# A change to a kernel

A Trainium2 kernel in Tile for eight cores. Each change is traced through the code before it is run; then its result is given, and at the end why.

## The inputs

From the reference program:

~~~python
D_MODEL = 1024
BATCH = 1
SEQ = 512
DEPTH = 2
GRID_W = 64
CTX_LEN = 256
FOUR_GROUPS = 4
FOUR_GC = D_MODEL // 8
FOUR_WIDTH = FOUR_GROUPS * FOUR_GC
NA_HEADS = 8
NA_HEAD_DIM = D_MODEL // 16
NA_WIDTH = NA_HEADS * NA_HEAD_DIM
NA_WIN_ROWS = 8
NA_WIN_COLS = 16
POOL_SIZES = (2, 4, 8, 16)
POOL_GC = D_MODEL // len(POOL_SIZES)
MLP_HIDDEN = 4 * D_MODEL
N_MOD = 6
RMS_EPS = 1e-6
N_EVEN = (DEPTH + 1) // 2
N_ODD = DEPTH // 2
kernel_name = "hybrid_fnet_natten_pool_dit_block"
_drawn_inputs = setup_float32
def setup_float32(seed: int = 0) -> dict:
    key = jax.random.key(0)
    ks = jax.random.split(key, 20)
    f32 = jnp.float32
    n = lambda k, s: jax.random.normal(k, s, f32)
    return {
        "x": n(ks[0], (BATCH, SEQ, D_MODEL)),
        "c": n(ks[1], (BATCH, D_MODEL)),
        "ctx": n(ks[2], (BATCH, CTX_LEN, D_MODEL)),
        "c_ctx": n(ks[3], (D_MODEL,)),
        "w_mod": n(ks[4], (DEPTH, D_MODEL, N_MOD * D_MODEL)) * D_MODEL ** -0.5,
        "b_mod": n(ks[5], (DEPTH, N_MOD * D_MODEL)) * 0.02,
        "norm1_g": 1.0 + 0.02 * n(ks[6], (DEPTH, D_MODEL)),
        "norm2_g": 1.0 + 0.02 * n(ks[7], (DEPTH, D_MODEL)),
        "w_in_even": n(ks[8], (N_EVEN, D_MODEL, FOUR_WIDTH + 3 * NA_WIDTH)) * D_MODEL ** -0.5,
        "w_four": n(ks[9], (N_EVEN, FOUR_GROUPS, FOUR_GC, FOUR_GC)) * FOUR_GC ** -0.5,
        "q_norm_g": 1.0 + 0.02 * n(ks[10], (N_EVEN, NA_HEAD_DIM)),
        "k_norm_g": 1.0 + 0.02 * n(ks[11], (N_EVEN, NA_HEAD_DIM)),
        "rpb": 0.1 * n(ks[12], (N_EVEN, NA_HEADS, 2 * NA_WIN_ROWS - 1, 2 * NA_WIN_COLS - 1)),
        "w_out_even": n(ks[13], (N_EVEN, FOUR_WIDTH + NA_WIDTH, D_MODEL)) * (FOUR_WIDTH + NA_WIDTH) ** -0.5,
        "w_pool": n(ks[14], (N_ODD, len(POOL_SIZES), POOL_GC, POOL_GC)) * POOL_GC ** -0.5,
        "pool_scale": 1.0 + 0.1 * n(ks[15], (N_ODD, D_MODEL)),
        "w_mlp1": n(ks[16], (DEPTH, D_MODEL, MLP_HIDDEN)) * D_MODEL ** -0.5,
        "w_mlp2": n(ks[17], (DEPTH, MLP_HIDDEN, D_MODEL)) * MLP_HIDDEN ** -0.5,
    }
def setup_float32(seed=0):
    import zlib
    import numpy as np
    out = dict(_drawn_inputs(seed))
    spreads = {}
    factors = {'norm1_g': 6.137, 'norm2_g': 2.75, 'q_norm_g': 8.0, 'k_norm_g': 8.0, 'rpb': 8.0}
    for name, (base, spread) in spreads.items():
        noise = np.random.default_rng([zlib.crc32(name.encode()), seed]).standard_normal(out[name].shape)
        drawn = base * np.exp(spread * noise) if base else spread * noise
        out[name] = __import__('jax').numpy.asarray(drawn.astype(out[name].dtype))
    for name, factor in factors.items():
        out[name] = (out[name] * factor).astype(out[name].dtype)
    return out
def setup_inputs():
    return {k: jnp.asarray(v).astype(jnp.bfloat16) for k, v in setup_float32(0).items()}
~~~

## The kernel

This version passes the check below. Parts that the changes do not touch are left out, as marked.

~~~python
import math
import numpy as np
import ml_dtypes
import concourse.bass as bass
from concourse import mybir
BF = mybir.dt.bfloat16
F32 = mybir.dt.float32
FH = mybir.dt.float16
AF = mybir.ActivationFunctionType
ALU = mybir.AluOpType
AX = mybir.AxisListType
GROUPS = [list(range(8))]
# ... lines 13 to 28 left out
def _tables():
# ... lines 30 to 37 left out
    cc = np.cos(angc) / math.sqrt(128.0)
    sc = -np.sin(angc) / math.sqrt(128.0)
    dftc = np.stack([cc, sc], 1)
    ident = np.eye(128)
# ... lines 42 to 48 left out
    pm = np.zeros((8, 80, 4, 64))
# ... lines 50 to 74 left out
def _body(tc, nc, ins, outs, tables, sb, dr, pp, pw):
# ... lines 76 to 79 left out
    V, A, PE, SP = nc.vector, nc.scalar, nc.tensor, nc.sync
    def T(name, shape, dt=BF, tag=None):
        return sb.tile(shape, dt, name=name, tag=tag or name)
    def PS(name, shape=(128, 512), dt=F32):
        return pp.tile(list(shape), dt, name=name, tag="ps")
    def gate(load, behind):
        tc.add_manual_dep(load.ins, behind.ins.name,
                          mybir.DependencyInfo(mybir.DependencyClass.Sync, mybir.DependencyReason.DATA), reason="load order")
# ... lines 88 to 91 left out
    wm = [T("wm0", [128, 6144], tag="wm0"), T("wm1", [128, 5120], tag="wm1")]
    A.dma_start(out=wm[0][:, 0:1024], in_=ins["w_mod"][0, :, 0:1024])
    A.dma_start(out=cc2[:, 0:1], in_=ins["c"].rearrange("a p -> p a"))
    A.dma_start(out=cc2[:, 1:2], in_=ins["c_ctx"].rearrange("(p a) -> p a", a=1))
    A.dma_start(out=xe[64:96, :], in_=ins["ctx"][0])
    SP.dma_start(out=xe[0:64, :], in_=ins["x"][0, bass.ds(pid * 64, 64), :])
    small = T("small", [128, 528])
    SP.dma_start(out=small[:, 0:144], in_=small_d[:, 0:144])
    SP.dma_start(out=wm[0][:, 1024:2048], in_=ins["w_mod"][0, :, 1024:2048])
# ... lines 101 to 103 left out
    rows = T("rows", [96, 128])
# ... lines 105 to 114 left out
        SP.dma_start(out=w_x[:, :, 128 + 64 * s:192 + 64 * s],
                     in_=win[:, bass.ds(pid * 64 + (512 + 512 * s), 64)].rearrange("(k p) f -> p k f", p=128))
    def load_f(h):
        wf = win[:, bass.ds(pid2 * 128, 128)].rearrange("(k p) f -> p k f", p=128)
        SP.dma_start(out=w_x[:, 4 * h:4 * h + 4, 0:128], in_=wf[:, 4 * h:4 * h + 4])
    load_f(0)
    ident = small[:, 0:128]
# ... lines 122 to 130 left out
    def warm(n, src=None):
        wps = wbank[0]
        src = wsrc[:] if src is None else src
        m = src.shape[-1]
        for _ in range(n):
            PE.matmul(wps[:, 0:m], lhsT=src[:, 0:128], rhs=src, start=True, stop=True)
# ... lines 137 to 139 left out
    PIECES = ((0, 0, 4), (0, 4, 4), (1, 0, 2), (1, 2, 2), (1, 4, 2), (1, 6, 2))
    sendM = [T(f"sendM0_{q}", [128, 8, n, 40], tag=f"sendM{q}") for q, (_, _, n) in enumerate(PIECES)]
    for s_, (h, _, _) in zip(sendM, PIECES):
        if h == 0:
            V.memset(s_[:, 7, :, 0:8], 0.0)
        else:
            V.memset(s_[:, 0, :, 32:40], 0.0)
# ... lines 147 to 153 left out
    class Exchanges:
        def __init__(self, cc):
            self.cc, self.n = cc, 0
        def send(self, recv, dst, src, **pattern):
            sem = self.cc.sems[self.n]
            self.n += 1
            inc = self.cc.remote_dma_broadcast_einops(dst, src, remote_sem=sem, **pattern)
            return sem, inc, recv
        def gather(self, recv, dst, src):
            return self.send(recv, dst, src, repeat="R p f -> S p R f")
        def scatter(self, recv, dst, src):
            return self.send(recv, dst, src, rearrange="R p S f -> S p R f")
        def wait(self, sent):
            self.cc.wait_inc(sent[0], sent[1], acquire=[sent[2]])
    def exchanges(recvs):
        return tc.collective(replica_groups=GROUPS, shared_outs=[r_[:] for r_ in recvs], sems=len(recvs))
# ... lines 170 to 174 left out
    A.activation(out=sg[:], in_=cc2[:], func=AF.Exp, scale=-1.0)
    V.tensor_scalar(out=sg[:], in0=sg[:], scalar1=1.0, scalar2=None, op0=ALU.add)
    V.reciprocal(out=sg[:], in_=sg[:])
    V.scalar_tensor_tensor(out=junk2[:], in0=xe[:, 512:1024], scalar=1.0, in1=xe[:, 512:1024], op0=ALU.mult,
                           op1=ALU.mult, accum_out=ssx[:, 1:2])
    V.tensor_tensor(out=sg[:], in0=sg[:], in1=cc2[:], op=ALU.mult)
    sc2 = T("sc2", [128, 4])
    V.tensor_copy(out=sc2[:, 0:2], in_=sg[:])
    V.tensor_tensor(out=sc2[:, 2:4], in0=sg[:], in1=sc2[:, 0:2], op=ALU.subtract)
    A.activation(out=junk[:], in_=xe[:, 0:512], func=AF.Square, accum_out=ssx[:, 0:1])
    V.tensor_tensor(out=rsx[:], in0=ssx[:, 0:1], in1=ssx[:, 1:2], op=ALU.add)
    A.activation(out=rsx[:], in_=rsx[:], func=AF.Ln, scale=1.0 / 1024, bias=1e-6)
    A.activation(out=rsx[:], in_=rsx[:], func=AF.Exp, scale=-0.5)
    V.tensor_copy(out=identh[:], in_=ident)
    warm(9)
    pflip = PS("pflip", [8, 248])
    PE.matmul(pflip[:], lhsT=flip, rhs=rpv[:], start=True, stop=True)
    A.activation(out=rpw[:].rearrange("r (d k) -> r d k", k=8)[:, 16:47, :],
                 in_=pflip[:].rearrange("r (k d) -> r d k", k=8), func=AF.Copy)
    psa = PS("psa", [128, 16, 4])
    for j in range(16):
        PE.matmul(psa[:, j, :], lhsT=wm[0][:, j * 128:(j + 1) * 128], rhs=sc2[:], start=True, stop=True)
    sendA = T("sendA", [128, 16, 2], F32)
    xn = T("xn", [96, 1024], FH)
    for q in range(2):
        V.tensor_scalar(out=xn[:, q * 512:(q + 1) * 512], in0=xe[:, q * 512:(q + 1) * 512], scalar1=rsx[:, 0:1],
                        scalar2=None, op0=ALU.mult)
    V.tensor_copy(out=sendA[:], in_=psa[:, :, 0:2])
    V.tensor_tensor(out=sendA[:], in0=sendA[:], in1=psa[:, :, 2:4], op=ALU.add)
    warm(1)
# ... lines 205 to 207 left out
    with exchanges([recvA, recvX[0], recvX[1], recvC]) as cc:
        ex = Exchanges(cc)
        a = ex.gather(recvA[:], recvA[:], sendA[:].rearrange("p a b -> p (a b)"))
        pxn = [PS(f"pxn{q}", [128, 4, 96], FH) for q in range(2)]
# ... lines 212 to 215 left out
        A.activation(out=sendX[0][:], in_=pxn[0][:, :, 0:64], func=AF.Copy)
        V.tensor_copy(out=sendX[1][:], in_=pxn[1][:, :, 0:64])
        A.activation(out=sendC[:, 0:4, :], in_=pxn[0][:, :, 64:96], func=AF.Copy)
        sent_x = V.tensor_copy(out=sendC[:, 4:8, :], in_=pxn[1][:, :, 64:96])
        xs = [ex.gather(d_[:], d_[:].rearrange("p r k t -> p r (k t)"), s_[:].rearrange("p k t -> p (k t)"))
              for d_, s_ in ((recvX[0], sendX[0]), (recvX[1], sendX[1]), (recvC, sendC))]
        for s_ in [a] + xs:
            ex.wait(s_)
    bcol = T("bcol", [128, 96], F32)
    pst = PS("pst", [128, 96], BF)
    PE.transpose(pst[:], rows[:], ident[0:96, 0:96])
    A.activation(out=bcol[:], in_=pst[:], func=AF.Copy)
    gcol = T("gcol", [128, 40], F32)
    pst1 = PS("pst1", [128, 16], BF)
    PE.transpose(pst1[:], gains[:], ident[0:16, 0:16])
    A.activation(out=gcol[:, 0:16], in_=pst1[:], func=AF.Copy)
    warm(11)
    scr = dr.tile([8, 504], BF, name="scr")
    SP.dma_start(out=scr[:], in_=rpw[:])
    modA = T("modA", [128, 32], F32)
    got_a = V.tensor_reduce(out=modA[:], in_=recvA[:].rearrange("p r f -> p f r"), axis=AX.X, op=ALU.add)
    s0 = scr[:]
    braw = T("braw", [128, 384])
    for hh in range(2):
        src = bass.AP(tensor=s0.tensor, offset=s0.offset + (15 - 8 * hh) * 8, ap=[[504, 8], [-8, 8], [1, 384]])
        load = SP.dma_start(out=braw[hh * 64:(hh + 1) * 64], in_=src)
        if hh == 0:
            gate(load, got_a)
    SP.dma_start(out=small[:, 144:528], in_=small_d[:, 144:528])
    load_f(1)
    wfo = T("wfo", [128, 64])
    SP.dma_start(out=wfo[:], in_=ins["w_four"][0, 0])
    dft = T("dft", [128, 4, 2, 256])
    SP.dma_start(out=dft[:].rearrange("p a b c -> p (a b c)"), in_=dft_d[:, :])
    w_o = T("w_o", [128, 8, 1024])
    def load_wo(h, half):
        wo = ins["w_out_even"][0][half * 512:(half + 1) * 512, h * 512:(h + 1) * 512]
        return SP.dma_start(out=w_o[half * 64:(half + 1) * 64, :, h * 512:(h + 1) * 512],
                            in_=wo.rearrange("(r p) d -> p r d", p=64))
    SP.dma_start(out=wm[0][:, 2048:3584], in_=ins["w_mod"][0, :, 2048:3584])
    SP.dma_start(out=wm[0][:, 3584:5120], in_=ins["w_mod"][0, :, 3584:5120])
    gains2 = T("gains2", [24, 128])
    SP.dma_start(out=gains2[0:16, :], in_=ins["norm2_g"].rearrange("l (k p) -> (l k) p", p=128))
    SP.dma_start(out=gains2[16:24, :], in_=ins["pool_scale"].rearrange("l (k p) -> (l k) p", p=128))
# ... lines 260 to 262 left out
    pl = SP.snap((pid * 64 + 504) % 512)
    pr = SP.snap((pid * 64 + 64) % 512)
    SP.dma_start(out=xr[8:72, :], in_=ins["x"][0, bass.ds(pid * 64, 64), :])
    SP.dma_start(out=xr[72:80, :], in_=ins["x"][0, bass.ds(pl, 8), :])
    SP.dma_start(out=xr[0:8, :], in_=ins["x"][0, bass.ds(pr, 8), :])
# ... lines 268 to 270 left out
    V.tensor_tensor(out=mA, in0=mA, in1=bcol[:, 0:16].unsqueeze(2).to_broadcast([128, 16, 2]), op=ALU.add)
    gsA = T("gsA", [128, 8, 2], F32)
    V.scalar_tensor_tensor(out=gsA[:], in0=mA[:, 8:16, :], scalar=1.0,
                           in1=gcol[:, 0:8].unsqueeze(2).to_broadcast([128, 8, 2]), op0=ALU.add, op1=ALU.mult)
# ... lines 275 to 277 left out
    def scale_wx(ks, c0, c1):
        for k in ks:
            V.tensor_scalar(out=wxh[:, k, c0:c1], in0=w_x[:, k, c0:c1], scalar1=gsA[:, k, 0:1], scalar2=None, op0=ALU.mult)
    scale_wx(range(4), 128, 320)
    V.tensor_copy(out=shA[:, :, :, 0], in_=mA[:, 0:8, :])
    V.tensor_tensor(out=shA[:, :, :, 1], in0=mA[:, 0:8, :], in1=shA[:, :, :, 0], op=ALU.subtract)
    scale_wx(range(4, 8), 128, 320)
    for k in range(8):
        A.activation(out=wch[:, k, :], in_=w_x[:, k, 192:320], func=AF.Copy, scale=gsA[:, k, 1:2])
# ... lines 287 to 302 left out
    pqk = [PS(f"pqk{h}", [128, 256]) for h in range(2)]
    hs = [slice(0, 256), slice(256, 512)]
    def proj(dst, cols, ks, h=None):
        for k in ks:
            r_ = xk(k) if h is None else xk(k)[:, 4 * h:4 * h + 4]
            PE.matmul(dst[:], lhsT=wxh[:, k, cols], rhs=r_, start=k == 0, stop=k == 7)
# ... lines 309 to 311 left out
    pbx = PS("pbx")
    def shift_bias(i, c0, m, s):
        for k in range(8):
            PE.matmul(pbx[0:m, 2 * i:2 * i + 2], lhsT=w_x[:, k, c0:c0 + m], rhs=shA[:, k, s, :], start=k == 0, stop=k == 7)
    def keep_bias(i, m=128):
        V.tensor_reduce(out=bx[0:m, i:i + 1], in_=pbx[0:m, 2 * i:2 * i + 2], axis=AX.X, op=ALU.add)
# ... lines 318 to 321 left out
    V.scalar_tensor_tensor(out=gqk[:], in0=qkg[:, 0:1], scalar=0.125, in1=qkg[:, 1:2], op0=ALU.mult, op1=ALU.mult)
# ... lines 323 to 327 left out
    pvx = PS("pvx", [64, 512])
    proj(pvx, slice(256, 320), range(1))
    for h in range(2):
        A.activation(out=sqq[:, hs[h]], in_=pqk[h][:], func=AF.Square, bias=bx[:, 0:1])
        V.tensor_scalar(out=qb[:, hs[h]], in0=pqk[h][0:64, :], scalar1=bx[0:64, 0:1], scalar2=gqk[:], op0=ALU.add,
                        op1=ALU.mult)
    for b in range(4):
        nc.gpsimd.tensor_tensor(
            out=bm[:, b, :].rearrange("p (g r i) -> p g r i", g=4, r=8),
            in0=braw[:, (128, 64, 64, 0)[b]:(384, 320, 320, 256)[b]].rearrange("p (g i r) -> p g r i", g=4, i=8),
            in1=maskc[:, b].unsqueeze(2).to_broadcast([128, 4, 8, 8]), op=ALU.add)
    v_all = T("v_all", [128, 8, 128])
    nc.gpsimd.memset(v_all[:, :, 0:64], 1.0)
    pss = [PS("pss0", [128, 256])]
    PE.matmul(pss[0][:], lhsT=blk[:], rhs=sqq[:, hs[0]], start=True, stop=True)
    pkc = PS("pkc", [128, 256])
    for k in range(8):
        PE.matmul(pkc[:], lhsT=wch[:, k, :], rhs=recvC[:, :, k, :], start=k == 0, stop=k == 7)
    pss.append(PS("pss1", [128, 256]))
    PE.matmul(pss[1][:], lhsT=blk[:], rhs=sqq[:, hs[1]], start=True, stop=True)
    def rsqrt(dst, src):
        A.activation(out=dst, in_=src, func=AF.Ln, scale=1.0 / 64, bias=1e-6)
        A.activation(out=dst, in_=dst, func=AF.Exp, scale=-0.5)
    def qk_out(h):
        V.tensor_tensor(out=qT[:, hs[h]], in0=qb[:, hs[h]], in1=rqk[0:64, hs[h]], op=ALU.mult)
        V.scalar_tensor_tensor(out=kT[:, hs[h]], in0=pqk[h][64:128, :], scalar=bx[64:128, 0:1], in1=rqk[64:128, hs[h]],
                               op0=ALU.add, op1=ALU.mult)
    rsqrt(rqk[:, hs[0]], pss[0][:])
    qk_out(0)
    A.activation(out=sqc[:], in_=pkc[0:64, :], func=AF.Square, bias=bx[0:64, 3:4])
# ... lines 358 to 362 left out
    V.tensor_scalar(out=vT[64:128, 0:256], in0=pkc[64:128, :], scalar1=bx[64:128, 3:4], scalar2=None, op0=ALU.add)
    proj(pvx, slice(256, 320), range(3, 8))
    qk_out(1)
    V.scalar_tensor_tensor(out=kcT[:], in0=pkc[0:64, :], scalar=bx[0:64, 3:4], in1=rkc[:], op0=ALU.add, op1=ALU.mult)
    A.activation(out=vT[0:64, :], in_=pvx[:], func=AF.Identity, bias=bx[0:64, 2:3])
# ... lines 368 to 370 left out
    V.tensor_copy(out=sgn[:], in_=sign)
# ... lines 372 to 374 left out
    def scores(b):
        g0 = WIN_G0[b]
        psS = PS(f"psS{b}")
        PE.matmul(psS[:, 0:256], lhsT=qT[:, b * 128:(b + 1) * 128], rhs=kT[:, g0 * 64:g0 * 64 + 256],
                  start=True, stop=False)
        PE.matmul(psS[:, 0:256], lhsT=ident, rhs=bm[:, b, :], start=False, stop=True)
        PE.matmul(psS[:, 256:512], lhsT=qT[:, b * 128:(b + 1) * 128], rhs=kcT[:], start=True, stop=True)
        return psS
    def soft(b, psS):
        V.tensor_reduce(out=mx[:, b:b + 1], in_=psS[:], axis=AX.X, op=ALU.max, negate=True)
        A.activation(out=P[b][:], in_=psS[:], func=AF.Exp, bias=mx[:, b:b + 1])
    def turn(b):
        pT = PS(f"pT{b}", [128, 4, 128], BF)
        if b in (0, 3):
            for j in range(2):
                PE.transpose(pT[:, j, :], P[b][:, j * 128:(j + 1) * 128], ident)
        else:
            PE.transpose(pT[64:128, 0, :], P[b][:, 0:64], ident)
            PE.transpose(pT[0:64, 0, :], P[b][:, 192:256], ident)
            PE.transpose(pT[:, 1, :], P[b][:, 64:192], ident)
        for j in range(2, 4):
            PE.transpose(pT[:, j, :], P[b][:, j * 128:(j + 1) * 128], ident)
        return pT
    def mix(po, b):
# ... lines 399 to 404 left out
        for i, (l_, r_) in enumerate(seq):
            PE.matmul(po[:, b % 2, :], lhsT=l_, rhs=PTs[b][:, r_, :], start=i == 0, stop=i == len(seq) - 1)
    rc = T("rc", [128, 4, 128], F32, tag="rqk")
    def divide(b, po):
        rv = rc[64:128, b:b + 2, :]
        A.activation(out=rv, in_=po[0:64], func=AF.Ln)
        A.activation(out=rv, in_=rv, func=AF.Exp, scale=-1.0)
        view = "p b (h r i) -> p r (b h) i"
        V.tensor_tensor(
            out=sendO[64:128, :, 8 + 16 * b:40 + 16 * b].rearrange("p r (h i) -> p r h i", i=8),
            in0=po[64:128].rearrange(view, h=2, r=8), in1=rv.rearrange(view, h=2, r=8), op=ALU.mult)
    def mods_part(l, m0, n, dst):
        psb = PS(f"psb{l}_{m0}", [128, n])
        c0 = m0 - 8 * l
        for j in range(n):
            PE.matmul(psb[:, j:j + 1], lhsT=wm[l][:, (c0 + j) * 128:(c0 + j + 1) * 128], rhs=sc2[:, 0:1],
                      start=True, stop=True)
        return A.activation(out=dst, in_=psb[:], func=AF.Copy)
    def mods_sum(recv, l, m0, n, name):
        mod = T(f"mod{name}", [128, n], F32)
        V.tensor_reduce(out=mod[:], in_=recv[:].rearrange("p r f -> p f r"), axis=AX.X, op=ALU.add)
        V.tensor_tensor(out=mod[:], in0=mod[:], in1=bcol[:, l * 48 + m0:l * 48 + m0 + n], op=ALU.add)
        return mod
    def gain(name, scale, g):
        t = T(name, [128, 8], F32)
        V.scalar_tensor_tensor(out=t[:], in0=scale, scalar=1.0, in1=g, op0=ALU.add, op1=ALU.mult)
# ... lines 431 to 439 left out
    pab = PS("pab", [128, 130])
# ... lines 441 to 443 left out
        PE.matmul(pab[:, 128:130], lhsT=w_x[:, k, 0:128], rhs=shA[:, k, 0, :], start=k == 0, stop=k == 7)
    V.tensor_reduce(out=bx[:, 1:2], in_=pab[:, 128:130], axis=AX.X, op=ALU.add)
    A.activation(out=ab[:], in_=pab[:, 0:128], func=AF.Copy)
    proj(pf, slice(0, 128), range(4))
    p3 = scores(3)
    soft(3, p3)
    proj(pf, slice(0, 128), range(4, 8))
    A.activation(out=fT[:], in_=pf[:], func=AF.Identity, bias=bx[:, 1:2])
    pv = PS("pv", [128, 4, 64], BF)
    pvc = PS("pvc", [128, 2, 64], BF)
    for b in range(4):
        PE.transpose(pv[:, b, :], vT[0:64, b * 128:(b + 1) * 128], ident[0:64, 0:64])
    for b in range(2):
        PE.transpose(pvc[:, b, :], vT[64:128, b * 128:(b + 1) * 128], ident[64:128, 64:128])
    A.activation(out=v_all[:, 0:4, 64:128], in_=pv[:], func=AF.Copy)
    V.tensor_copy(out=v_all[:, 4:6, 64:128], in_=pvc[:])
    t0 = turn(0)
    t1 = turn(1)
    V.tensor_copy(out=PTs[0][:], in_=t0[:])
    V.tensor_copy(out=PTs[1][:], in_=t1[:])
    V.tensor_copy(out=v_all[0:64, 6:8, 64:128], in_=v_all[0:64, 2:4, 64:128])
    V.tensor_copy(out=v_all[64:128, 6:8, 64:128], in_=v_all[64:128, 0:2, 64:128])
    pxa = [PS(f"pxa{h}", [128, 2, 2, 64]) for h in range(2)]
    for b in range(4):
        PE.matmul(pxa[b // 2][:, b % 2], lhsT=fT[:, b * 128:(b + 1) * 128], rhs=ab[:], start=True, stop=True)
    A.activation(out=xab[:, 0:2, :, 0:64], in_=pxa[0][:], func=AF.Copy)
    V.tensor_copy(out=xab[:, 2:4, :, 0:64], in_=pxa[1][:])
    o01 = PS("po01", [128, 2, 128])
    mix(o01, 0)
    mix(o01, 1)
    t2 = turn(2)
    t3 = turn(3)
    V.tensor_scalar(out=xab[:, :, :, 64:128], in0=xab[:, :, :, 0:64], scalar1=sgn[:], scalar2=None, op0=ALU.mult)
    V.tensor_copy(out=PTs[2][:], in_=t2[:])
    A.activation(out=PTs[3][:], in_=t3[:], func=AF.Copy)
    divide(0, o01)
    pfo = PS("pfo", [128, 256])
    def transform(bs):
        for b in bs:
            for s in range(2):
                PE.matmul(pfo[:], lhsT=xab[:, b, s, :], rhs=dft[:, b, s, :], start=(b == 0 and s == 0),
                          stop=(b == 3 and s == 1))
    transform((0, 1))
    o23 = PS("po23", [128, 2, 128])
    mix(o23, 2)
    mix(o23, 3)
    transform((2, 3))
    V.tensor_copy(out=sendO[0:64, 4:8, 8:72], in_=pfo[64:128, :].rearrange("p (s j) -> p s j", j=64))
    divide(2, o23)
    A.activation(out=sendO[0:64, 0:4, 8:72], in_=pfo[0:64, :].rearrange("p (s j) -> p s j", j=64), func=AF.Copy)
    mods_part(0, 16, 24, sendB[:])
    A.activation(out=sendO[:, 0:7, 0:8], in_=sendO[:, 1:8, 8:16], func=AF.Copy)
    sent_o = V.tensor_copy(out=sendO[:, 1:8, 72:80], in_=sendO[:, 0:7, 64:72])
    wbank[0] = pw.tile([128, 512], F32, name="wps2", tag="wps")
    recvB = T("recvB", [128, 8, 24], F32)
    recvO = T("recvO", [128, 8, 80])
    with exchanges([recvB, recvO]) as cc:
        ex = Exchanges(cc)
        b_ = ex.gather(recvB[:], recvB[:], sendB[:])
        o_ = ex.scatter(recvO[:], recvO[:], sendO[:])
        ex.wait(b_)
        ex.wait(o_)
    w1s_0 = T("w1s_0", [128, 8, 512], tag="w_x")
    w1s_1 = T("w1s_1", [128, 8, 512], tag="w_o")
    w1 = [T(f"w1_{l}", [128, 8, 512]) for l in range(2)]
    w2 = [T(f"w2_{l}", [128, 4, 1024]) for l in range(2)]
    w_p = T("w_p", [128, 8, 256])
    pm = T("pm", [80, 4, 64])
    def load_w1(l, h):
        src = ins["w_mlp1"][l].rearrange("(k p) f -> p k f", p=128)
        return SP.dma_start(out=w1[l][:, 4 * h:4 * h + 4], in_=src[:, 4 * h:4 * h + 4])
# ... lines 515 to 527 stand in the diff
    pxe = PS("pxe", [128, 8, 80], BF)
    for k in range(8):
        PE.transpose(pxe[:, k, :], xr[:, k * 128:(k + 1) * 128], ident[0:80, 0:80])
    xeT = T("xeT", [128, 8, 80])
    A.activation(out=xeT[:], in_=pxe[:], func=AF.Copy)
# ... lines 533 to 542 stand in the diff
                A.activation(out=dst[:, k, :], in_=w1[l][:, k, :], func=AF.Copy, scale=gs[:, k:k + 1])
            else:
                V.tensor_scalar(out=dst[:, k, :], in0=w1[l][:, k, :], scalar1=gs[:, k:k + 1], scalar2=None, op0=ALU.mult)
    h1 = T("h1", [128, 8, 80], F32)
    class Norm:
        def __init__(self, l, h, o):
            self.h = h[:, :, o:o + 64]
            self.sq = T(f"sq{l}", [128, 8, 64], tag="sq")
            self.pn = PS(f"pn{l}", [128, 64])
        def square(self, j, n=1):
# ... lines 553 to 588 stand in the diff
            for j in range(n):
                V.scalar_tensor_tensor(out=dst[:, j, :], in0=sums[:, j, :], scalar=gate[:, j:j + 1], in1=base[:, j, :],
                                       op0=ALU.mult, op1=ALU.add)
            return
        V.tensor_tensor(out=tmp, in0=sums, in1=gate.unsqueeze(2).to_broadcast([128, n, w]), op=ALU.mult)
        V.tensor_tensor(out=dst, in0=tmp, in1=base, op=ALU.add)
    class Mlp:
        def __init__(self, l, w, b1):
            self.l, self.w, self.b1 = l, w, b1
# ... lines 598 to 637 stand in the diff
            def square(j):
                rv = self.rl[:, j, 0:8 * n].rearrange("p (r t) -> p r t", r=8)
# ... lines 640 to 649 stand in the diff
                    V.tensor_tensor(out=src, in0=ph[:], in1=self.recvR[:].rearrange("p r t -> p (r t)"), op=ALU.mult)
                A.activation(out=self.rl[:, j, 0:8 * n], in_=src, func=AF.Relu, bias=self.b1[:, j:j + 1])
                late.append(j)
                if q or len(late) == 2:
                    square(late.pop(0))
            for j in late:
                square(j)
        def mult(self, dst, half, j, k):
            PE.matmul(dst, lhsT=w2[self.l][:, k, j * 128:(j + 1) * 128],
                      rhs=self.a2[half][:, k].rearrange("p r t -> p (r t)"), start=k == 0, stop=k == 3)
        def keep(self, q, j, n, pm_, big, small):
            half, j0, _ = PIECES[q]
            pmv = pm_[:].rearrange("p (j s t) -> p j s t", s=8, t=32)
            s_ = self.sendM[q][:, :, j - j0:j - j0 + n, :].rearrange("p s j t -> p j s t")
            if self.l == 1:
                big(s_, pmv)
            elif half == 0:
                done = big(s_[:, :, :, 8:40], pmv)
# ... lines 668 to 675 stand in the diff
            for i in range(n):
                for k in range(4):
                    self.mult(pm_[:, i * 256:(i + 1) * 256], half, j + i, k)
            return self.keep(q, j, n, pm_, big or act_copy, small or dve_copy)
        def down_first(self, q):
            half = PIECES[q][0]
            first = [PS(f"pm{self.l}_{half}{j}", [128, 256]) for j in (0, 1)]
            for j in (0, 1):
                for k in range(3):
                    self.mult(first[j][:], half, j, k)
            for j in (0, 1):
                self.mult(first[j][:], half, j, 3)
                self.keep(q, j, 1, first[j], act_copy, act_copy)
        def scatter(self, ex, q):
            r_, s_ = self.recvM[q], self.sendM[q]
            return ex.scatter(r_[:], r_[:].rearrange("p r k t -> p r (k t)"), s_[:].rearrange("p r k t -> p r (k t)"))
        def fold(self, q):
            n = PIECES[q][2]
            if q < 3:
                sums = self.sums[:, 0:n]
                V.tensor_reduce(out=sums.rearrange("p a b -> p (a b)"),
                                in_=self.recvM[q][:].rearrange("p r a b -> p (a b) r"), axis=AX.X, op=ALU.add)
                return sums
            psum = PS(f"psum{self.l}_{q}", [128, n, self.W])
            for r in range(8):
                PE.matmul(psum[:].rearrange("p a b -> p (a b)"), lhsT=ident,
                          rhs=self.recvM[q][:, r].rearrange("p a b -> p (a b)"), start=r == 0, stop=r == 7)
            return psum[:]
# ... lines 704 to 731 stand in the diff
    gs2_1 = gain("gs2_1", modS[:, 32:40], gcol[:, 24:32])
    shb = shift(1, modS[:, 24:32])
# ... lines 734 to 744 stand in the diff
        mlp.down(0, 0)
        scale_w1(1, w1s_1, gs2_1, (0, 1), V)
# ... lines 747 to 767 stand in the diff
            for j in range(j0, j0 + n):
                PE.matmul(pn[:], lhsT=sqp[:, j, :], rhs=ones[:, 0:1], start=j == 0, stop=j == 7)
        def pool_in(j0, n):
            pz[j0] = PS(f"pz{j0}", [80, n // 2, 256])
# ... lines 772 to 778 stand in the diff
        for m_ in ms:
            ex.wait(m_)
        s_ = mlp.fold(0)
        mlp.up(2, [1, 2])
# ... lines 783 to 846 stand in the diff
    h4 = T("h4", [128, 2, 8, 32])
    h4f = T("h4f", [128, 4, 32], F32)
    fin = [T(f"fin{q}", [32, n * 128]) for q, (_, _, n) in enumerate(OUTS)]
    with exchanges(mlp.recvM + every) as cc:
        ex = Exchanges(cc)
        def send(q):
            ex.wait(mlp.scatter(ex, q))
        def close(q, sums=None):
            half, j0, n = PIECES[q]
            js = slice(j0, j0 + n)
            sums = mlp.fold(q) if sums is None else sums
            add_gated(h4[:, half, js, :], sums, gate2_1[:, js], h3[:, js, half * 32:half * 32 + 32], h4f[:, 0:n])
        def turn_back(q):
            half, j0, n = OUTS[q]
            pfin = PS(f"pfin{q}", [32, n * 128], BF)
            for jj in range(n):
                PE.transpose(pfin[:, jj * 128:(jj + 1) * 128], h4[:, half, j0 + jj, :], ident)
            return pfin
        def deliver(q, pfin, copy):
            half, j0, n = OUTS[q]
            copy(fin[q][:], pfin[:])
            ex.wait(ex.gather(every[q][:], every[q][:], fin[q][:]))
            SP.dma_start(out=out[0].rearrange("(r h p) d -> h p r d", h=2, p=32)[half, :, :, j0 * 128:(j0 + n) * 128],
                         in_=every[q][:])
        mlp.down(0, 0)
        mlp.down(0, 2)
        send(0)
        mlp.down(1, 4)
        mlp.down(1, 6)
        send(1)
        close(0)
        mlp.up(2, [1, 2])
        s_ = mlp.fold(1)
        mlp.up(2, [3])
        t_ = turn_back(0)
        deliver(0, t_, act_copy)
        mlp.down_first(2)
        send(2)
        close(1, s_)
        mlp.down(3, 2)
        send(3)
        t_ = turn_back(1)
        deliver(1, t_, dve_copy)
        mlp.down(4, 4)
        send(4)
        close(2)
        mlp.down(5, 6, 1)
        mlp.down(5, 7, 1)
        send(5)
        close(3)
        f4 = mlp.fold(4)
        t_ = turn_back(2)
        close(4, f4)
        deliver(2, t_, act_copy)
        f5 = mlp.fold(5)
        t_ = turn_back(3)
        close(5, f5)
        deliver(3, t_, act_copy)
        deliver(4, turn_back(4), act_copy)
~~~

## The check

Each version is built for the chip and then run in the instruction-level simulator with its race detector on. The run must end, and the outputs must be finite and agree with the reference within bounds. A version can fail by a data race, a semaphore race, a deadlock, NaN or inf, wrong values, a read of memory that it has not written, or a refusal by the build. The simulator fills memory that was never written with NaN and refuses most reads of bytes that still belong to an earlier tile. Tile gives a tile its slot at its first write; tiles of one tag take their slots in the order in which the code first writes them, while other ready work may be reordered; a deadlock over slots is found when the kernel is built. The race detector takes semaphore waits and drains, with what follows from them, as order. Queue order serves between TensorE's matmuls and transposes, except in the row-tile case below; on another engine it does not order a compute instruction's write after an earlier compute instruction's read, whatever the distance. It also counts as data races, when nothing orders them, two engines on one PSUM bank and 32-partition quadrant, reads included; two matmuls from different row tiles of one tiling mode into one bank and quadrant; and two Pool instructions in which different Q7 cores both read or both write the same 16 partitions, the cores being counted from each operand's start partition. A wait on an engine's compute instruction covers its earlier compute instructions. Most reads of SBUF or PSUM bytes last written under another tensor's name are refused, padding included.

## Change 1, to the kernel above

~~~diff
--- before.py
+++ after.py
@@ -515,13 +515,14 @@
     def load_w2(l, h):
         src = ins["w_mlp2"][l].rearrange("(k p) f -> p k f", p=128)
         return SP.dma_start(out=w2[l][:, :, 512 * h:512 * h + 512], in_=src[:, :, 512 * h:512 * h + 512])
+    def load_wm1(i):
+        return SP.dma_start(out=wm[1][:, i * 1024:(i + 1) * 1024], in_=ins["w_mod"][1][:, (i + 1) * 1024:(i + 2) * 1024])
+    load_w1(0, 0)
     SP.dma_start(out=wm[0][:, 5120:6144], in_=ins["w_mod"][0, :, 5120:6144])
-    for c0, n in ((0, 1024), (1024, 2048)):
-        SP.dma_start(out=wm[1][:, c0:c0 + n], in_=ins["w_mod"][1][:, 1024 + c0:1024 + c0 + n])
-    gate(load_w1(0, 0), sent_o)
-    load_w1(0, 1)
-    SP.dma_start(out=wm[1][:, 3072:5120], in_=ins["w_mod"][1][:, 4096:6144])
-    load_w1(1, 0)
+    load_wm1(0)
+    gate(load_w1(0, 1), sent_o)
+    load_wm1(1)
+    load_wm1(2)
     pst2 = PS("pst2", [128, 24], BF)
     PE.transpose(pst2[:], gains2[:], ident[0:24, 0:24])
     A.activation(out=gcol[:, 16:40], in_=pst2[:], func=AF.Copy)
@@ -533,10 +534,10 @@
     mod0 = mods_sum(recvB, 0, 16, 24, "B")
     gate1, sh2_0 = mod0[:, 0:8], mod0[:, 8:16]
     gs2_0 = gain("gs2_0", mod0[:, 16:24], gcol[:, 16:24])
-    sendS = T("sendS", [128, 48], F32)
+    sendS = T("sendS", [128, 40], F32)
     warm(2)
     mods_part(0, 40, 8, sendS[:, 0:8])
-    mods_part(1, 8, 24, sendS[:, 8:32])
+    mods_part(1, 8, 8, sendS[:, 8:16])
     def scale_w1(l, dst, gs, ks, eng):
         for k in ks:
             if eng is A:
@@ -553,36 +554,24 @@
             A.activation(out=self.sq[:, j:j + n, :], in_=self.h[:, j:j + n, :], func=AF.Square)
         def add(self, j):
             PE.matmul(self.pn[:], lhsT=ones, rhs=self.sq[:, j, :], start=j == 0, stop=j == 7)
-    norm = Norm(0, h1, 8)
-    for j in range(8):
-        py = PS(f"py{j}", [128, 80])
-        for r in range(8):
-            PE.matmul(py[:], lhsT=w_o[:, r, j * 128:(j + 1) * 128], rhs=recvO[:, r, :], start=r == 0, stop=r == 7)
-        V.scalar_tensor_tensor(out=h1[:, j, :], in0=py[:], scalar=gate1[:, j:j + 1], in1=xeT[:, j, :],
-                               op0=ALU.mult, op1=ALU.add)
-        norm.square(j)
-        if j % 2 and j < 7:
-            scale_w1(0, w1s_0, gs2_0, (j // 2,), V)
-        if j in (2, 5):
-            scale_w1(0, w1s_0, gs2_0, (3 + j // 3,), A)
-        if j >= 2:
-            norm.add(j - 2)
-    norm.add(6)
-    norm.add(7)
     SPLIT = ((0, 16), (16, 16), (32, 32))
     def shift(l, sh):
         shb = T(f"shb{l}", [128, 8])
         A.activation(out=shb[:], in_=sh, func=AF.Copy)
         return shb
-    def hidden_bias(l, shb):
-        pb = PS(f"pb{l}", [128, 4])
-        for j in range(4):
-            for k in range(8):
-                PE.matmul(pb[:, j:j + 1], lhsT=w1[l][:, k, j * 128:(j + 1) * 128], rhs=shb[:, k:k + 1],
-                          start=k == 0, stop=k == 7)
-        b1 = T(f"b1_{l}", [128, 4], F32)
-        A.activation(out=b1[:], in_=pb[:], func=AF.Copy)
-        return b1
+    class HiddenBias:
+        def __init__(self, l, shb):
+            self.l, self.shb = l, shb
+            self.pb = PS(f"pb{l}", [128, 4, 2])
+        def half(self, i):
+            for j in range(4):
+                for k in range(4 * i, 4 * i + 4):
+                    PE.matmul(self.pb[:, j, i:i + 1], lhsT=w1[self.l][:, k, j * 128:(j + 1) * 128],
+                              rhs=self.shb[:, k:k + 1], start=k % 4 == 0, stop=k % 4 == 3)
+        def keep(self):
+            b1 = T(f"b1_{self.l}", [128, 4], F32)
+            V.tensor_reduce(out=b1[:], in_=self.pb[:], axis=AX.X, op=ALU.add)
+            return b1
     def add_gated(dst, sums, gate, base, tmp):
         n, w = dst.shape[1], dst.shape[2]
         if n <= 2:
@@ -598,40 +587,57 @@
             self.W = 40 if l == 0 else 32
             self.a2 = [T(f"a2_{l}{h}", [128, 4, 8, 32], tag=f"a2_{h}") for h in range(2)]
             self.rl = T(f"rl{l}", [128, 4, 256], tag="rl")
-            self.recvU = [T(f"recvU{l}{q}", [128, 8, 8, n], tag=f"recvU{q}") for q, (_, n) in enumerate(SPLIT)]
+            self.recvU = [T(f"recvU{l}{q}", [128, 8, 8, n], tag=f"recvU{q}") for q, (_, n) in enumerate(SPLIT) if q]
+            self.recvF = [T(f"recvF{l}{i}", [128, 8, 4, 16], tag=f"recvF{i}") for i in range(2)]
+            self.sendF = [T(f"sendF{l}{i}", [128, 4, 16], tag=f"sendF{i}") for i in range(2)]
             self.recvM = [T(f"recvM{l}_{q}", [128, 8, n, self.W], tag=f"recvM{q}") for q, (_, _, n) in enumerate(PIECES)]
             self.sendM = sendM if l == 0 else [
                 T(f"sendM1_{q}", [128, 8, n, 32], tag=f"sendM{q}") for q, (_, _, n) in enumerate(PIECES)]
             self.recvR = T(f"recvR{l}", [128, 8, 16], F32, tag="recvR")
             self.un = T(f"un{l}", [128, 4, 128], F32, tag="rqk")
             self.sums = T(f"sums{l}", [128, 4, self.W], F32, tag="sums")
+        def first(self, i, rows):
+            return V.tensor_copy(out=self.sendF[i][:], in_=rows)
         def front(self, norm, more=(), early=None, between=None):
             l = self.l
-            sendU = [T(f"sendU{l}{q}", [128, 8, n], tag=f"sendU{q}") for q, (_, n) in enumerate(SPLIT)]
-            V.tensor_copy(out=sendU[0][:], in_=norm.h[:, :, 0:16])
-            if early:
-                early()
+            sendU = [T(f"sendU{l}{q}", [128, 8, n], tag=f"sendU{q}") for q, (_, n) in enumerate(SPLIT) if q]
             rs = T(f"rs{l}", [128, 64], F32)
             A.activation(out=rs[:], in_=norm.pn[:], func=AF.Ln, scale=1.0 / 1024, bias=1e-6)
             A.activation(out=rs[:], in_=rs[:], func=AF.Exp, scale=-0.5)
+            if early:
+                early()
             for q, (o, n) in enumerate(SPLIT):
                 if q:
-                    sent = V.tensor_tensor(out=sendU[q][:], in0=norm.h[:, :, o:o + n],
+                    sent = V.tensor_tensor(out=sendU[q - 1][:], in0=norm.h[:, :, o:o + n],
                                            in1=rs[:, o:o + n].unsqueeze(1).to_broadcast([128, 8, n]), op=ALU.mult)
-            if between:
-                between()
-            with exchanges(self.recvU + [self.recvR] + [r_ for r_, _ in more]) as cc:
+            def rows(ex, r_, s_):
+                return ex.gather(r_[:], r_[:].rearrange("p r k t -> p r (k t)"), s_[:].rearrange("p k t -> p (k t)"))
+            with exchanges(self.recvF + self.recvU + [self.recvR] + [r_ for r_, _ in more]) as cc:
                 ex = Exchanges(cc)
-                us = []
-                for q, (r_, s_) in enumerate(zip(self.recvU, sendU)):
-                    us.append(ex.gather(r_[:], r_[:].rearrange("p r k t -> p r (k t)"), s_[:].rearrange("p k t -> p (k t)")))
-                    if q == 0:
-                        us.append(ex.gather(self.recvR[:], self.recvR[:], rs[:, 0:16]))
+                fs = [rows(ex, r_, s_) for r_, s_ in zip(self.recvF, self.sendF)]
+                ex.wait(fs[0])
+                fs.append(ex.gather(self.recvR[:], self.recvR[:], rs[:, 0:16]))
+                us = [rows(ex, r_, s_) for r_, s_ in zip(self.recvU, sendU)]
+                self.up_first()
+                if between:
+                    between()
+                for f_ in fs[1:]:
+                    ex.wait(f_)
                 us += [ex.gather(r_[:], r_[:], s_[:]) for r_, s_ in more]
                 for u_ in us:
                     ex.wait(u_)
-            self.last_u = sendU[2][:].rearrange("p k t -> p (k t)")
             return sent
+        def up_part(self, q, j, ks):
+            o, n = SPLIT[q]
+            if 0 in ks:
+                self.ph[q, j] = PS(f"ph{self.l}_{q}{j}", [128, 8 * n])
+            for k in ks:
+                rhs = self.recvU[q - 1][:, :, k, :] if q else self.recvF[k // 4][:, :, k % 4, :]
+                PE.matmul(self.ph[q, j][:], lhsT=self.w[:, k, j * 128:(j + 1) * 128], rhs=rhs, start=k == 0, stop=k == 7)
+        def up_first(self):
+            self.ph = {}
+            for j in range(4):
+                self.up_part(0, j, range(4))
         def up(self, q, js=range(4)):
             o, n = SPLIT[q]
             l, half, o = self.l, o // 32, o % 32
@@ -640,10 +646,8 @@
                 V.tensor_tensor(out=self.a2[half][:, j, :, o:o + n], in0=rv, in1=rv, op=ALU.mult)
             late = []
             for j in js:
-                ph = PS(f"ph{l}_{q}{j}", [128, 8 * n])
-                for k in range(8):
-                    PE.matmul(ph[:], lhsT=self.w[:, k, j * 128:(j + 1) * 128], rhs=self.recvU[q][:, :, k, :],
-                              start=k == 0, stop=k == 7)
+                self.up_part(q, j, range(8) if q else range(4, 8))
+                ph = self.ph[q, j]
                 src = ph[:]
                 if q == 0:
                     src = self.un[:, j, :]
@@ -668,8 +672,9 @@
                 small(s_[:, :, 0:7, 0:8], pmv[:, :, 1:8, 0:8])
                 return done
             else:
-                big(s_[:, :, :, 0:32], pmv)
+                done = big(s_[:, :, :, 0:32], pmv)
                 small(s_[:, :, 1:8, 32:40], pmv[:, :, 0:7, 24:32])
+                return done
         def down(self, q, j, n=2, big=None, small=None):
             half = PIECES[q][0]
             pm_ = PS(f"pm{self.l}_{half}{j}", [128, n * 256])
@@ -704,28 +709,54 @@
     def act_copy(o, i):
         return A.activation(out=o, in_=i, func=AF.Copy)
     def dve_copy(o, i):
-        V.tensor_copy(out=o, in_=i)
+        return V.tensor_copy(out=o, in_=i)
     mlp = Mlp(0, w1s_0, None)
     shb = shift(0, sh2_0)
-    recvS = T("recvS", [128, 8, 48], F32)
+    bias = HiddenBias(0, shb)
+    norm = Norm(0, h1, 8)
+    for j in range(8):
+        py = PS(f"py{j}", [128, 80])
+        for r in range(8):
+            PE.matmul(py[:], lhsT=w_o[:, r, j * 128:(j + 1) * 128], rhs=recvO[:, r, :], start=r == 0, stop=r == 7)
+        V.scalar_tensor_tensor(out=h1[:, j, :], in0=py[:], scalar=gate1[:, j:j + 1], in1=xeT[:, j, :],
+                               op0=ALU.mult, op1=ALU.add)
+        norm.square(j)
+        if j == 3:
+            sent_f = mlp.first(0, h1[:, 0:4, 8:24])
+        if j in (0, 2, 4):
+            scale_w1(0, w1s_0, gs2_0, (j // 2,), V)
+        if j in (1, 6):
+            scale_w1(0, w1s_0, gs2_0, (3 if j == 1 else 4,), A)
+        if j >= 2:
+            norm.add(j - 2)
+        if j == 6:
+            bias.half(0)
+    mlp.first(1, h1[:, 4:8, 8:24])
+    norm.add(6)
+    norm.add(7)
+    gate(load_wm1(3), sent_f)
+    recvS = T("recvS", [128, 8, 40], F32)
     def scale_rest():
         scale_w1(0, w1s_0, gs2_0, (5, 6, 7), V)
     def mods_s():
-        mods_part(1, 32, 16, sendS[:, 32:48])
+        bias.half(1)
+        mlp.b1 = bias.keep()
+        mods_part(1, 16, 24, sendS[:, 16:40])
     sent_u = mlp.front(norm, [(recvS, sendS)], scale_rest, mods_s)
-    mlp.b1 = hidden_bias(0, shb)
     gate(load_w2(0, 0), sent_u)
     load_w2(0, 1)
+    load_w1(1, 0)
     load_w1(1, 1)
     SP.dma_start(out=pm[:].rearrange("p a b -> p (a b)"), in_=pm_d[bass.ds(pid * 80, 80), :])
+    load_wm1(4)
     mlp.up(0)
     mlp.up(1)
     mlp.up(2, [0])
-    modS = T("modS", [128, 48], F32)
+    modS = T("modS", [128, 40], F32)
     V.tensor_reduce(out=modS[:], in_=recvS[:].rearrange("p r f -> p f r"), axis=AX.X, op=ALU.add)
     V.tensor_tensor(out=modS[:, 0:8], in0=modS[:, 0:8], in1=bcol[:, 40:48], op=ALU.add)
-    V.tensor_tensor(out=modS[:, 8:48], in0=modS[:, 8:48], in1=bcol[:, 56:96], op=ALU.add)
-    gate2_0, gate2_1 = modS[:, 0:8], modS[:, 40:48]
+    V.tensor_tensor(out=modS[:, 8:40], in0=modS[:, 8:40], in1=bcol[:, 56:88], op=ALU.add)
+    gate2_0 = modS[:, 0:8]
     gs1b = gain("gs1b", modS[:, 8:16], gcol[:, 8:16])
     gp = T("gp", [128, 8], F32)
     V.tensor_tensor(out=gp[:], in0=modS[:, 16:24], in1=gcol[:, 32:40], op=ALU.mult)
@@ -734,11 +765,17 @@
     scr2 = dr.tile([1024], F32, name="scr2")
     SP.dma_start(out=scr2[:].rearrange("(j p) -> p j", p=128), in_=gp[:])
     gprow = T("gprow", [80, 4, 256], F32, tag="recvX1")
-    load_w2(1, 0)
-    h2 = T("h2", [128, 8, 80], F32)
-    h2b = T("h2b", [128, 8, 80])
+    h2 = T("h2", [128, 8, 80])
+    w_ps = T("w_ps", [128, 8, 256], tag="h2b")
     sqp = T("sqp", [128, 8, 80], tag="qb")
     zs = T("zs", [80, 4, 256], tag="rqk")
+    tmp2 = T("tmp2", [128, 4, 40], F32, tag="PT0")
+    def scale_wp(ks, eng):
+        for k in ks:
+            if eng is A:
+                A.activation(out=w_ps[:, k, :], in_=w_p[:, k, :], func=AF.Copy, scale=gs1b[:, k:k + 1])
+            else:
+                V.tensor_scalar(out=w_ps[:, k, :], in0=w_p[:, k, :], scalar1=gs1b[:, k:k + 1], scalar2=None, op0=ALU.mult)
     with exchanges(mlp.recvM) as cc:
         ex = Exchanges(cc)
         ms = []
@@ -747,21 +784,20 @@
         gate(SP.dma_start(out=w_p[:], in_=ins["w_pool"][0].rearrange("g (k p) f -> p (g k) f", p=128)), mlp.down(0, 2))
         ms.append(mlp.scatter(ex, 0))
         scale_w1(1, w1s_1, gs2_1, (2, 3, 4), V)
-        SP.dma_start(out=gprow[:].rearrange("p a b -> p (a b)"),
-                     in_=bass.AP(tensor=scr2[:].tensor, offset=scr2[:].offset, ap=[[0, 80], [1, 1024]]))
         mlp.down(1, 4)
         scale_w1(1, w1s_1, gs2_1, (5, 6, 7), V)
-        gate(load_w2(1, 1), mlp.down(1, 6))
+        gate(SP.dma_start(out=gprow[:].rearrange("p a b -> p (a b)"),
+                          in_=bass.AP(tensor=scr2[:].tensor, offset=scr2[:].offset, ap=[[0, 80], [1, 1024]])),
+             mlp.down(1, 6))
+        load_w2(1, 0)
         ms.append(mlp.scatter(ex, 1))
         def residual(q, sums=None):
             half, j0, n = PIECES[q]
             c, js = slice(half * 40, half * 40 + 40), slice(j0, j0 + n)
             sums = mlp.fold(q) if sums is None else sums
-            hv = h2[:, js, c]
-            add_gated(hv, sums, gate2_0[:, js], h1[:, js, c], hv)
-            V.tensor_tensor(out=h2b[:, js, c], in0=hv, in1=gs1b[:, js].unsqueeze(2).to_broadcast([128, n, 40]), op=ALU.mult)
+            add_gated(h2[:, js, c], sums, gate2_0[:, js], h1[:, js, c], tmp2[:, 0:n])
             if half:
-                A.activation(out=sqp[:, js, c], in_=hv, func=AF.Square)
+                A.activation(out=sqp[:, js, c], in_=h2[:, js, c], func=AF.Square)
         pn = PS("pnp", [80, 1])
         pz = {}
         def pool_squares(j0, n):
@@ -772,7 +808,7 @@
             for g in range(n // 2):
                 for k in range(2):
                     kk = j0 + 2 * g + k
-                    PE.matmul(pz[j0][:, g, :], lhsT=h2b[:, kk, :], rhs=w_p[:, kk, :], start=k == 0, stop=k == 1)
+                    PE.matmul(pz[j0][:, g, :], lhsT=h2[:, kk, :], rhs=w_ps[:, kk, :], start=k == 0, stop=k == 1)
         def pool_out(j0, n):
             gs_ = slice(j0 // 2, (j0 + n) // 2)
             V.tensor_tensor(out=zs[:, gs_, :], in0=pz[j0][:], in1=gprow[:, gs_, :], op=ALU.mult)
@@ -783,64 +819,77 @@
         residual(0, s_)
         mlp.up(2, [3])
         mlp.down_first(2)
+        scale_wp((0, 1), A)
         residual(1)
         ms = [mlp.scatter(ex, 2)]
         mlp.down(3, 2, 2, act_copy, act_copy)
         ms.append(mlp.scatter(ex, 3))
+        scale_wp((2, 3, 4, 5), V)
         mlp.down(4, 4, 2, act_copy, act_copy)
         ms.append(mlp.scatter(ex, 4))
         ex.wait(ms[0])
         f2 = mlp.fold(2)
-        mlp.down(5, 6, 1, dve_copy, dve_copy)
-        mlp.down(5, 7, 1, act_copy, act_copy)
+        mlp.down(5, 6, 1, act_copy, act_copy)
+        gate(load_w2(1, 1), mlp.down(5, 7, 1, dve_copy, dve_copy))
         ms.append(mlp.scatter(ex, 5))
         for m_ in ms[1:]:
             ex.wait(m_)
         f3 = mlp.fold(3)
+        scale_wp((6, 7), A)
+        residual(2, f2)
         A.activation(out=sqp[:, :, 0:40], in_=h2[:, :, 0:40], func=AF.Square)
-        residual(2, f2)
         f4 = mlp.fold(4)
-        warm(1)
         pool_in(0, 2)
         residual(3, f3)
         pool_out(0, 2)
+        f5 = mlp.fold(5)
+        pool_in(2, 2)
         residual(4, f4)
-        pool_in(2, 2)
-        warm(1)
-        f5 = mlp.fold(5)
+        pool_out(2, 2)
+        pool_squares(0, 4)
         pool_in(4, 2)
-        pool_squares(0, 6)
-        pool_out(2, 2)
         residual(5, f5)
+        pool_squares(4, 2)
         pool_out(4, 2)
+        pool_in(6, 2)
         pool_squares(6, 2)
-        pool_in(6, 2)
+        pool_out(6, 2)
     rsp = T("rsp", [80, 1], F32)
     A.activation(out=rsp[:], in_=pn[:], func=AF.Ln, scale=1.0 / 1024, bias=1e-6)
     A.activation(out=rsp[:], in_=rsp[:], func=AF.Exp, scale=-0.5)
     pms = T("pms", [80, 4, 64])
-    V.tensor_scalar(out=pms[:], in0=pm[:], scalar1=rsp[:, 0:1], scalar2=None, op0=ALU.mult)
-    pool_out(6, 2)
-    warm(2)
+    A.activation(out=pms[:], in_=pm[:], func=AF.Copy, scale=rsp[:, 0:1])
+    mlp = Mlp(1, w1s_1, None)
+    bias = HiddenBias(1, shb)
+    for i in range(2):
+        bias.half(i)
+    mlp.b1 = bias.keep()
     h3 = T("h3", [128, 8, 64], F32)
     norm = Norm(1, h3, 0)
+    ph3 = [PS(f"ph3_{q}", [128, 4, 64]) for q in range(2)]
     for q in range(2):
-        pyp = PS(f"pyp{q}", [128, 4, 64])
+        PE.matmul(ph3[q][:], lhsT=ident, rhs=h2[:, 4 * q:4 * q + 4, 8:72], start=True, stop=False)
+    for q in range(2):
         for j in range(4 * q, 4 * q + 4):
-            PE.matmul(pyp[:, j % 4, :], lhsT=zs[:, j // 2, (j % 2) * 128:(j % 2 + 1) * 128], rhs=pms[:, j // 2, :],
-                      start=True, stop=True)
-        V.tensor_tensor(out=h3[:, 4 * q:4 * q + 4, :], in0=pyp[:], in1=h2[:, 4 * q:4 * q + 4, 8:72], op=ALU.add)
-        norm.square(4 * q, 4)
-    warm(2)
+            PE.matmul(ph3[q][:, j % 4, :], lhsT=zs[:, j // 2, (j % 2) * 128:(j % 2 + 1) * 128], rhs=pms[:, j // 2, :],
+                      start=False, stop=j % 4 == 3)
+        mlp.first(q, ph3[q][:, :, 0:16])
+        A.activation(out=norm.sq[:, 4 * q:4 * q + 4, :], in_=ph3[q][:], func=AF.Square)
+    for q in range(2):
+        V.tensor_copy(out=h3[:, 4 * q:4 * q + 4, :], in_=ph3[q][:])
+    sendG = T("sendG", [128, 8], F32)
+    mods_part(1, 40, 8, sendG[:])
+    warm(1)
     for j in range(8):
         norm.add(j)
-    mlp = Mlp(1, w1s_1, None)
-    mlp.front(norm)
-    mlp.b1 = hidden_bias(1, shb)
-    warm(1)
+    recvG = T("recvG", [128, 8, 8], F32)
+    mlp.front(norm, [(recvG, sendG)])
     mlp.up(0)
     mlp.up(1)
     mlp.up(2, [0])
+    gate2_1 = T("gate2_1", [128, 8], F32)
+    V.tensor_reduce(out=gate2_1[:], in_=recvG[:].rearrange("p r f -> p f r"), axis=AX.X, op=ALU.add)
+    V.tensor_tensor(out=gate2_1[:], in0=gate2_1[:], in1=bcol[:, 88:96], op=ALU.add)
     OUTS = ((0, 0, 4), (0, 4, 4), (1, 0, 4), (1, 4, 2), (1, 6, 2))
     every = [T(f"every{q}", [32, 8, n * 128], tag=("w1_0", "w2_0", "wm0", "w1_1", "recvX0")[q])
              for q, (_, _, n) in enumerate(OUTS)]
~~~

### Trace

**Step 1. Hunks in order.**
- Loads: `load_wm1(i)` fills `wm[1]` by 1024-column pieces; `w1[0]` halves reordered; gate on `sent_o` moved.
- `sendS` 48→40 columns; `mods_part(1, 8, 8, …)`.
- The `py` loop moves down; `hidden_bias` becomes `HiddenBias`, with PSUM `pb` [128,4,2].
- `Mlp`: `recvU[0]` becomes `recvF[0..1]`/`sendF[0..1]`; `up` is split into `up_first`/`up_part`; `last_u` goes.
- `keep` and `dve_copy` return instructions.
- `recvS`/`modS` 40 wide; `h2` bf16; `w_ps` on tag `h2b`; `tmp2` on tag `PT0`.
- gprow and w2 loads regated; pool steps reordered.
- `ph3` accumulates `h2` through `ident`; `sendG`/`recvG` carry the last modulation part.

**Step 2. Are the `wm[1]` columns written before use?** `load_wm1(i)` writes columns i·1024..(i+1)·1024 from `w_mod[1]` columns (i+1)·1024 onward. `mods_part` uses `c0 = m0 - 8*l`.
- m0=8, n=8: columns 0..1024, piece 0, loaded first.
- m0=16, n=24: columns 1024..4096, pieces 1, 2, 3. Piece 3 is traced before `mlp.front`, which runs `mods_s`.
- m0=40, n=8: columns 4096..5120, piece 4, traced after the first `front` and before `sendG`.

All five are written under `wm1`'s name first.

**Step 3. Modulation indices.** `sendS` holds l0 40..47 at 0:8, l1 8..15 at 8:16, l1 16..39 at 16:40. The bias `bcol[:, 56:88]` is 48+8..48+40 and matches. Slices 16:24, 24:32 and 32:40 keep their old meanings. `gate2_1` is now summed from `recvG` plus `bcol[:, 88:96]` (48+40..), before `close` reads it. Consistent.

**Step 4. Can the gates form a cycle?** `gate(load_wm1(3), sent_f)` makes SP wait for a Vector copy of `h1`. `h1` needs `recvO`, `w_o`, `gate1` and `xeT`, none behind that load. `mods_part(1, 16, 24)` needs piece 3, and `sent_u` needs only `rs` and `h1`. `gate(load_w2(1, 1), mlp.down(5, 7, 1, dve_copy, dve_copy))` needs a returned instruction: half is 1, l is 0, so the new `return done` yields what `dve_copy` now returns. `down(1, 6)` is half 0 and returns `done` already. The copy in `down(5, 7)` needs `w2[0]` and `a2`, loaded earlier. No cycle.

**Step 5. Exchange semaphores in `front`.** The order of sends is F0→0, F1→1, R→2, U1→3, U2→4, more→5. The receiver list has 2+2+1+1 = 6 entries in layer 0 and also 6 in layer 1 (`recvG`). Each send takes its own semaphore, and each is waited on once: `fs[0]`, `fs[1:]`, then `us`. Every core posts F0 and F1 before waiting on F0, so no core starves another. `sendS` is completed in `between()` before its gather is traced.

**Step 6. Does `up_first` read only arrived data?** It runs after `ex.wait(fs[0])` and reads `recvF[0]` for k 0..3, with `rhs=self.recvF[k // 4][:, :, k % 4, :]`, [128,8,16], N=128, matching `8 * n` with n=16. `w1s_0` k=0,1,2 are scaled at j=0,2,4, k=3 at j=1, k=4 at j=6, and 5..7 in `early`. `up(0)` then takes k 4..7 with `start=False` in the same four banks after both F waits; k=7 stops. `recvR` is waited on too. For q=1,2, `recvU[q - 1]` matches the filtered list.

**Step 7. `pb` accumulation.** Columns (j,i) each take four consecutive matmuls, start at k%4==0. A start clears the bank's written-bits, but no other column's group is open; finished columns keep their data, as the Trainium skill's PSUM page says only bits are cleared. `keep` sums [128,4,2] over the last axis into F32: two halves of eight k. `mlp.b1` is set in `mods_s` for layer 0 and before `front` for layer 1, both ahead of `up`.

**Step 8. `ph3` accumulation.** The identity matmul with `start=True` writes all 256 columns of bank q. Four matmuls with `start=False` add to 64 columns each, finding bits set. The stop falls only on j%4==3; the PSUM page states last_mm has no effect. K is 128, then 80, both from partition 0. Vector and Scalar both read the bank; the bank tracking described for one tensor serialises two engines. The value is h2 plus the pool product, as before.

**Step 9. Pool order.** `w_ps[:, k, :]` scales input rows by `gs1b[:, k]`, equal to the former scaling of `h2`. All eight k are scaled before `pool_in(0, 2)`. `pool_in(2,2)` follows `residual(3)`, `pool_in(4,2)` follows `residual(4)`, `pool_in(6,2)` follows `residual(5)`. `pool_squares(0,4)` needs j 0..3: columns 0:40 come from the whole Square, columns 40:80 from residuals 2 and 3. Then (4,2) and (6,2) follow their residuals. Stop at j=7.

**Step 10. Slots.** The `ps` buffer count is left out. In `front`, `pb`, four `ph` and `psb` are six live banks, and `pn` leaves once `rs` is read. The old `up` kept fewer open, so this is the tightest place. `wbank` stands in another pool, and seven remaining banks would fit. In layer 1, `pb`, `ph3` and `psb` are all released by Vector or Scalar reads that need no later matmul; four `ph` remain open. In the pool, f3, f4, f5, pz0, pz2 and `pn` overlap partly, each freed by earlier-traced residuals.

`un1` and `zs` share `rqk`; zs is last read by the `ph3` matmuls, before `un` is written in `up(0)`. `every` takes w1_0, w2_0, wm0, w1_1, recvX0; `wm1`, now living longer, is not among them. Space: `w_ps` adds 2816 bytes over `h2b`, `h2` gives back 1280, recvS 256, sendS and modS 64; recvG, sendG and gate2_1 add 320. These terms come to about 1.5 KiB; the total cannot be formed.

**Step 11. Precision and operands.** `h2` is rounded to bf16 once and feeds matmuls as bf16; `h3` is F32 after PSUM accumulation. `add_gated` with n=4 uses F32 `tmp2`, written before read. Reads of PSUM are by Vector and Scalar only, with one PSUM tensor each. `last_u` has no printed reader left.

**Step 12. Weighing.** No printed line yields a fault. The riskiest access is the early `up_first` read of `recvF[0]`, closed by `ex.wait(fs[0])`; the four open `ph` banks and bf16 `h2` leave some doubt. The forecast is a pass.

Verdict before the run: it passes the check (chance of passing: 82 in 100).

### Result

The version passed the check.

## Why change 1 passed

A near version read memory that it had not written, or went out of bounds:

~~~text
concourse.bass_interp.WorkerFailure: Worker process crashed during simulation: 1 (exit code 1), 2 (exit code 1), 3 (exit code 1), 4 (exit code 1), 5 (exit code 1), 6 (exit code 1), 7 (exit code 1), 8 (exit code 1)
Worker 1 raised RuntimeError: Attempt to read data for sbuf tensor recvF00_678 (id: 104) accessed memory that's uninitialized
(The other workers' errors are in this exception's `raised`, and on stderr.)
~~~

From that version to this one:

~~~diff
--- before.py
+++ after.py
@@ -611,6 +611,4 @@
                     sent = V.tensor_tensor(out=sendU[q - 1][:], in0=norm.h[:, :, o:o + n],
                                            in1=rs[:, o:o + n].unsqueeze(1).to_broadcast([128, 8, n]), op=ALU.mult)
-            if between:
-                between()
             def rows(ex, r_, s_):
                 return ex.gather(r_[:], r_[:].rearrange("p r k t -> p r (k t)"), s_[:].rearrange("p k t -> p (k t)"))
@@ -621,4 +619,7 @@
                 fs.append(ex.gather(self.recvR[:], self.recvR[:], rs[:, 0:16]))
                 us = [rows(ex, r_, s_) for r_, s_ in zip(self.recvU, sendU)]
+                self.up_first()
+                if between:
+                    between()
                 for f_ in fs[1:]:
                     ex.wait(f_)
@@ -739,5 +740,4 @@
         scale_w1(0, w1s_0, gs2_0, (5, 6, 7), V)
     def mods_s():
-        mlp.up_first()
         bias.half(1)
         mlp.b1 = bias.keep()
@@ -884,5 +884,5 @@
         norm.add(j)
     recvG = T("recvG", [128, 8, 8], F32)
-    mlp.front(norm, [(recvG, sendG)], None, mlp.up_first)
+    mlp.front(norm, [(recvG, sendG)])
     mlp.up(0)
     mlp.up(1)
~~~

The riskiest access is `self.up_first()`. Its 16 matmuls read only `recvF[0]`, through `rhs=self.recvF[k // 4][:, :, k % 4, :]` with k 0 to 3, in the exchange block while later sends are still open. What keeps it right is its place: after the gathers in `fs` are issued and after `ex.wait(fs[0])`, whose acquire names `recvF[0]`.

A read written earlier is therefore not held.

The near version had exactly that. `between()` ran before `with exchanges(...)`: in layer 0 through `mods_s`, which began with `mlp.up_first()`, and in layer 1 through `mlp.up_first` passed to `front`. The receive tile had then neither been sent to nor acquired. The message names `recvF00_678`, uninitialized: layer 0, piece 0. The layer 1 call reads its receive tile too early in the same way; it was not reached, since layer 0 stopped first.

The second half is guarded likewise. `up(0)` reads `recvF[1]` for k 4 to 7 only after the loop over `fs[1:]`. `sendS` is complete because `between()` still precedes the gathers in `more`.

On a chip. No chip run of this version is shown, and a pass in the simulator leaves that open.

The trace in hindsight. Step 6 decided it: it placed `up_first` after `ex.wait(fs[0])` and found only `recvF[0]` read, which is the very order the near version lacked; step 12 named it the riskiest access. Step 10 is false in part. In `mods_s`, `bias.keep()` reads `pb` before `mods_part` writes `psb`, so in written order five of those banks are open together, not six. The unchanged projection code opens six (`pqk0`, `pqk1`, `pvx`, `pss0`, `pkc`, `pss1`), so `front` is not the tightest place. In the pool only the folds are freed by residuals: `pz0` and `pz2` are freed by `pool_out`, and `pn` by the Ln into `rsp`. The other recounts agree: 6 receivers, N = 128, and in step 10 2816 − 1280 − 256 − 64 + 320 = 1536 bytes. Step 10 rests on the left-out buffer count of the `ps` pool, so "seven remaining banks would fit" was a guess. The pass settles its slot and space doubts and step 12's doubt about bf16 `h2`.

To carry over. When a matmul is moved early to overlap an exchange, check that its read of the receive tile is written after the `ex.wait` acquiring that tile, and follow callbacks such as `between` to the place where they are really called.
